# A change to a kernel

A Trainium2 kernel in Tile. Each change is traced through the code before it is run; then its result is given, and at the end why.

## The inputs

From the reference program:

~~~python
D_MODEL = 1024
BATCH = 1
SEQ = 2048
DEPTH = 1
MIX_WIDTH = D_MODEL
GLA_WIDTH = MIX_WIDTH // 2
GLA_HEADS = 4
GLA_DV = GLA_WIDTH // GLA_HEADS
GLA_DK = GLA_DV // 2
GLA_KEY_WIDTH = GLA_HEADS * GLA_DK
GATE_RANK = 16
GATE_TAU = 16.0
CHUNK = 64
FNET_WIDTH = MIX_WIDTH - GLA_WIDTH
FNET_GROUPS = 4
FNET_GDIM = FNET_WIDTH // FNET_GROUPS
LN_EPS = 1e-5
RMS_EPS = 1e-6
DEEPNORM_ALPHA = (2.0 * DEPTH) ** 0.25
DEEPNORM_BETA = (8.0 * DEPTH) ** -0.25
_SPLITS = [GLA_KEY_WIDTH,
           GLA_KEY_WIDTH,
           GLA_WIDTH,
           GATE_RANK,
           GATE_RANK,
           GLA_WIDTH,
           FNET_WIDTH,
           FNET_WIDTH]
IN_WIDTH = sum(_SPLITS)
_OFFSETS = list(np.cumsum(_SPLITS)[:-1])
kernel_name = "hybrid_gla_fnet_deepnorm_encoder"
_drawn_inputs = setup_inputs
def setup_inputs(seed: int = 0) -> dict:
    key = jax.random.key(seed)
    ks = jax.random.split(key, 12)
    x = jax.random.normal(ks[0], (BATCH, SEQ, D_MODEL), jnp.float32)
    w_in = jax.random.normal(ks[1], (DEPTH, D_MODEL, IN_WIDTH), jnp.float32) * D_MODEL ** -0.5
    v0, v1 = 2 * GLA_KEY_WIDTH, 2 * GLA_KEY_WIDTH + GLA_WIDTH
    w_in = w_in.at[:, :, v0:v1].multiply(DEEPNORM_BETA)
    w_gate_up_fwd = jax.random.normal(ks[2], (DEPTH, GATE_RANK, GLA_KEY_WIDTH), jnp.float32) * GATE_RANK ** -0.5
    b_gate_fwd = jax.random.normal(ks[3], (DEPTH, GLA_KEY_WIDTH), jnp.float32) * 0.1
    w_gate_up_bwd = jax.random.normal(ks[4], (DEPTH, GATE_RANK, GLA_KEY_WIDTH), jnp.float32) * GATE_RANK ** -0.5
    b_gate_bwd = jax.random.normal(ks[5], (DEPTH, GLA_KEY_WIDTH), jnp.float32) * 0.1
    gla_norm_g = 1.0 + 0.02 * jax.random.normal(ks[6], (DEPTH, GLA_WIDTH), jnp.float32)
    w_fnet = jax.random.normal(ks[7], (DEPTH, FNET_GROUPS, FNET_GDIM, FNET_GDIM), jnp.float32) * FNET_GDIM ** -0.5
    w_out = jax.random.normal(ks[8], (DEPTH, MIX_WIDTH, D_MODEL), jnp.float32) * (MIX_WIDTH ** -0.5 * DEEPNORM_BETA)
    ln_g = 1.0 + 0.02 * jax.random.normal(ks[9], (DEPTH, D_MODEL), jnp.float32)
    ln_b = 0.02 * jax.random.normal(ks[10], (DEPTH, D_MODEL), jnp.float32)
    return {"x": x, "w_in": w_in, "w_gate_up_fwd": w_gate_up_fwd, "b_gate_fwd": b_gate_fwd,
            "w_gate_up_bwd": w_gate_up_bwd, "b_gate_bwd": b_gate_bwd, "gla_norm_g": gla_norm_g,
            "w_fnet": w_fnet, "w_out": w_out, "ln_g": ln_g, "ln_b": ln_b}
def setup_inputs(seed=0):
    import zlib
    import numpy as np
    out = dict(_drawn_inputs(seed))
    spreads = {}
    factors = {'w_gate_up_fwd': 4.062,
     'b_gate_fwd': 8.0,
     'w_gate_up_bwd': 3.977,
     'b_gate_bwd': 8.0,
     'gla_norm_g': 8.0,
     'ln_g': 2.85,
     'ln_b': 2.921}
    for name, (base, spread) in spreads.items():
        noise = np.random.default_rng([zlib.crc32(name.encode()), seed]).standard_normal(out[name].shape)
        drawn = base * np.exp(spread * noise) if base else spread * noise
        out[name] = __import__('jax').numpy.asarray(drawn.astype(out[name].dtype))
    for name, factor in factors.items():
        out[name] = (out[name] * factor).astype(out[name].dtype)
    return out
~~~

## The kernel

This version passes the check below. Parts that the changes do not touch are left out, as marked.

~~~python
import math
from contextlib import ExitStack
import numpy as np
import concourse.bass as bass
import concourse.tile as tile
from concourse import mybir
F32 = mybir.dt.float32
F32R = mybir.dt.float32r
BF16 = mybir.dt.bfloat16
U8 = mybir.dt.uint8
I32 = mybir.dt.int32
AF = mybir.ActivationFunctionType
ALU = mybir.AluOpType
PSUM = bass.MemoryType.PSUM
DRAM = bass.MemoryType.DRAM
P = 128
SEQ = 2048
DM = 1024
KB = DM // P
BLK = 256
NBLK = SEQ // BLK
NCH = SEQ // P
H = 4
TAU = 16.0
ALPHA = 2.0 ** 0.25
LN_EPS = 1e-5
RMS_EPS64 = 64e-6
MID = 63
WARM = 11
LIMIT = 28.0
NS = 6
LAST = ((0, 1), (0, 2), (0, 6), (0, 5), (0, 3), (1, 1), (1, 6), (0, 7), (1, 7), (0, 4), (1, 4), (1, 5), (1, 3), (1, 2))
CAP = (LIMIT + 1.0) * TAU
def f32(ap):
    return ap.bitcast(F32)
class Kern:
    def __init__(self, tc, ctx, a):
        self.tc, self.nc, self.ctx, self.a = tc, tc.nc, ctx, a
    def pool(self, name, bufs=1, space=None, ctx=None):
        kw = {} if space is None else {"space": space}
        return (ctx or self.ctx).enter_context(self.tc.tile_pool(name=name, bufs=bufs, **kw))
    def split(self, hi, lo, src, lo_eng=None, hi_eng=None):
        nc = self.nc
        if hi_eng is None:
            nc.scalar.copy(out=hi, in_=src)
        else:
            hi_eng.tensor_copy(out=hi, in_=src)
        return (lo_eng or nc.vector).tensor_tensor(out=lo, in0=src, in1=f32(hi), op=ALU.subtract)
    def load_w(self, tag, src, nkb, cols, eng=None):
        nc = self.nc
        w = self.wpool.tile([P, 2, nkb, cols], F32R, name=tag + "_w", tag=tag)
        for k in range(nkb):
            for c in range(0, cols, 512):
                cs = slice(c, c + 512)
                raw = self.xpool.tile([P, 512], F32, name="wraw", tag="wraw", bufs=4)
                nc.sync.dma_start(out=raw, in_=src[:, k, cs])
                self.split(w[:, 0, k, cs], w[:, 1, k, cs], raw, eng, eng)
        return w
    def load_x(self, b, lo_eng=None):
        nc = self.nc
        halves = []
        for hf in range(2):
            raw = self.xpool.tile([P, 4, BLK], F32, name="xraw", tag="xraw", bufs=2)
            self.x_dma = nc.sync.dma_start(out=raw, in_=self.a["xt"][b, :, 4 * hf:4 * hf + 4, :])
            t = self.xpool.tile([P, 2, 4, BLK], F32R, name="xhl", tag="xhl", bufs=4)
            self.x_lo = self.split(t[:, 0], t[:, 1], raw, lo_eng)
            halves.append(t)
        return halves
    def proj_t(self, ps, xh, w, c0):
        for k in range(KB):
            x = xh[k // 4]
            for i, (s, m) in enumerate(((0, 0), (0, 1), (1, 0))):
                mm = self.nc.tensor.matmul(ps, w[:, s, k, c0:c0 + P], x[:, m, k % 4, :],
                                           start=(k == 0 and i == 0), stop=(k == KB - 1 and i == 2))
        return mm
    def proj_n(self, ps, xh, w, t, c0, cols, ks=range(KB)):
        for k in ks:
            x = xh[k // 4]
            for i, (s, m) in enumerate(((0, 0), (0, 1), (1, 0))):
                self.nc.tensor.matmul(ps, x[:, s, k % 4, t * P:(t + 1) * P], w[:, m, k, c0:c0 + cols],
                                      start=(k == 0 and i == 0), stop=(k == KB - 1 and i == 2))
    def ps(self, tag, shape, bufs):
        return self.psum.tile(shape, F32, name=tag, tag=tag, bufs=bufs)
    def mm(self, shape):
        return self.ps("mm", shape, 4)
    def pa(self, shape):
        return self.ps("pa", shape, 2)
    def pg(self, shape):
        return self.ps("pg", shape, 2)
    def run(self):
# ... lines 91 to 95 left out
        self.u_d = d.tile([P, NCH, 512], F32, name="u_d")
        self.zf_d = [d.tile([P, 4, BLK], F32, name=f"zf_d{b}") for b in range(NBLK)]
        self.zg_d = [d.tile([P, 4, BLK], F32, name=f"zg_d{b}") for b in range(NBLK)]
        self.mf_d = d.tile([P, 4, SEQ], F32, name="mf_d")
        self.q_d = [d.tile([P, 4, BLK], F32, name=f"q_d{b}") for b in range(NBLK)]
        self.qr_d = [d.tile([P, 2, BLK], F32, name=f"qr_d{b}") for b in range(NBLK)]
        self.kr_d = [d.tile([P, 2, BLK], F32, name=f"kr_d{b}") for b in range(NBLK)]
        self.oi_d = [d.tile([P, 2, 512], F32, name=f"oi_d{b}") for b in range(NBLK)]
# ... lines 104 to 112 left out
    def open_main(self, ctx):
        self.mctx = ctx
        self.wpool = self.pool("wts", ctx=ctx)
        self.xpool = self.pool("xs", ctx=ctx)
    def phase1(self):
        nc, a = self.nc, self.a
        V, G = nc.vector, nc.gpsimd
        ADD, SUB = ALU.add, ALU.subtract
        with ExitStack() as ctx:
            wt = {}
            big = [self.wpool.tile([P, 4, 2, 4, BLK], F32R, name=t + "_s", tag=t) for t in ("wC", "wB")]
# ... lines 124 to 126 left out
            for j, c in enumerate((1, 2)):
                wt[1, c] = [self.fpool.tile([P, 4, BLK], F32R, name="w4", tag=f"h{2 * j + i}") for i in range(2)]
            src = (a["w_u"], a["w_zf"])
            def w_split(u, c, raw):
                self.split(wt[u, c][0], wt[u, c][1], raw)
            ts = [[self.fpool.tile([P, 2, BLK], F32, name="ws", tag=f"t{2 - 2 * u + h}") for h in range(2)]
                  + [self.xpool.tile([P, 2, BLK], F32, name="ws", tag="wraw", bufs=4) for h in range(2)] for u in range(2)]
            def w_half(u, c, o):
                for h in range(2):
                    ks = slice(2 * h, 2 * h + 2)
                    self.split(wt[u, c][0][:, ks], wt[u, c][1][:, ks], ts[u][2 * o + h])
            def w_prep(rp):
                RW = {}
                def load(u, qs):
                    for q in qs:
                        RW[u, q] = rp.tile([P, 4, BLK], F32, name="raww", tag="raww", bufs=6)
                        nc.sync.dma_start(out=RW[u, q], in_=src[u][:, q // 2 * 4:q // 2 * 4 + 4, q % 2 * BLK:(q % 2 + 1) * BLK])
                load(0, (0, 2, 1, 3))
                load(1, (0, 2))
                for u in range(2):
                    T = ts[u]
                    r = lambda q, h: RW[u, q][:, 2 * h:2 * h + 2]
                    def sub(o, x, y):
                        V.tensor_tensor(out=o, in0=x, in1=y, op=SUB)
# ... lines 151 to 170 left out
            def w_late():
                t = self.wpool.tile([P, 4, 2, 4, BLK], F32R, name="wA_s", tag="wA")
                for j, c in enumerate(((0, 7), (1, 7), (0, 4), (1, 4))):
                    wt[c] = [t[:, j, i] for i in range(2)]
                for c, o in ((7, 0), (4, 1)):
                    for u in (1, 0):
                        w_half(u, c, o)
            self.gn = self.const.tile([P, 4], F32, name="gn")
            def zg_first(rp):
                w = self.wzg = self.wpool.tile([P, 2, KB, 512], F32R, name="wA_w", tag="wA")
                xh = [[self.xpool.tile([P, 2, 4, BLK], F32R, name="xhl", tag="xhl", bufs=4) for _ in range(2)] for _ in range(2)]
                ps = {}
                def load(dst, src, hi, lo):
                    nc.sync.dma_start(out=dst, in_=src)
                    self.split(hi, lo, dst)
                def raw():
                    return rp.tile([P, 4, BLK], F32, name="raww", tag="raww", bufs=6)
                def mms(bs, cs, ks):
                    for k in ks:
                        for b in bs:
                            for c in cs:
                                if k == 0:
                                    ps[b, c] = self.pa([P, BLK]) if b and c > 1 else self.mm([P, BLK])
                                for i, (s, m) in enumerate(((0, 0), (0, 1), (1, 0))):
                                    nc.tensor.matmul(ps[b, c], w[:, s, k, c * P:(c + 1) * P], xh[b][k // 4][:, m, k % 4],
                                                     start=(k == 0 and i == 0), stop=(k == KB - 1 and i == 2))
                for hf in range(2):
                    xr = self.xpool.tile([P, 4, BLK], F32, name="xraw", tag="xraw", bufs=2)
# ... lines 199 to 221 left out
            def zg_out(b, c, ps, zp, n=1):
                zs = zp.tile([P, 2, BLK], F32, name="zs", tag=f"t{c}")
                nc.scalar.activation(out=zs[:, 0:n], in_=ps, func=AF.Silu)
                nc.scalar.activation(out=zs[:, 0:n], in_=zs[:, 0:n], func=AF.Copy, scale=self.gn[:, c:c + 1])
                for i in range(n):
                    nc.sync.dma_start(out=self.zg_d[b + i][:, c], in_=zs[:, i])
            steps = [(pr, q) for pr in range(1, NBLK // 2) for q in range(4)]
            xq = {}
            def load_q(i):
                if i >= len(steps):
                    return
                pr, q = steps[i]
                raw = self.xpool.tile([P, 2, 2, BLK], F32, name="xraw", tag="xraw", bufs=2)
                for b in range(2):
                    nc.sync.dma_start(out=raw[:, :, b], in_=a["xt"][2 * pr + b, :, 2 * q:2 * q + 2, :])
                t = self.xpool.tile([P, 2, 2, 2, BLK], F32R, name="xhl", tag="xhl", bufs=4)
                self.split(t[:, 0], t[:, 1], raw)
                xq[i] = t
# ... lines 240 to 271 left out
            def slot(dt=F32R):
                i = cnt[0] % NS
                cnt[0] += 1
                return (self.xpool if i < 4 else st).tile([P, 2, 4, BLK], dt, name="x", tag="xhl" if i < 4 else "xh2",
                                                          bufs=4 if i < 4 else NS - 4)
            def quad_x(p, q):
                return a["xt"][2 * p + q // 2][:, q % 2 * 4:q % 2 * 4 + 4]
            def x_raw(p, q, load=True):
                i = cnt[1] % 4
                cnt[1] += 1
                t = (self.xpool if i < 2 else st).tile([P, 4, BLK], F32, name="xraw", tag="xraw", bufs=2)
                if load:
                    nc.sync.dma_start(out=t, in_=quad_x(p, q))
                return t
            def x_split(x, c, raw):
                if c not in x:
                    x[c] = slot()
                self.split(x[c][:, 0], x[c][:, 1], raw)
            def x_sum(o, i, j, op=SUB):
                V.tensor_tensor(out=o, in0=i, in1=j, op=op)
# ... lines 292 to 305 left out
            def x_prep(p, x):
                a11 = x_raw(p, 0)
                x_split(x, 1, a11)
                yield
                a12 = x_raw(p, 1)
                x_split(x, 2, a12)
                yield
                yield from x_rest(x, a11, a12, x_raw(p, 2), x_raw(p, 3))
            ORDER = (6, 5, 3, 7, 4)
            def product(u, c, x):
                ps = self.mm([P, 2, BLK])
                w, xc = wt[u, c], [x[c][:, i] for i in range(2)]
                s_, m_ = (xc, w) if u == 0 else (w, xc)
                for i in range(2):
                    for k in range(4):
                        for j, (s, m) in enumerate(((0, 0), (0, 1), (1, 0))):
                            nc.tensor.matmul(ps[:, i], s_[s][:, k, i * P:(i + 1) * P], m_[m][:, k],
                                             start=(k == 0 and j == 0), stop=(k == 3 and j == 2))
                return ps
            acc = {}
            def tmp(p, u, n):
                acc[p, u, n] = (st if u else self.fpool).tile([P, 2, BLK], F32, name=f"t{u}{n}", tag=f"t{n}")
            def store(u, n, p, i, j):
                t = acc.pop((p, u, n))
                if u:
                    self.last_silu = nc.scalar.activation(out=t, in_=t, func=AF.Silu)
                    nc.sync.dma_start(out=self.zf_d[2 * p + i][:, 2 * j:2 * j + 2], in_=t)
                else:
                    nc.sync.dma_start(out=self.u_d[:, 4 * p + 2 * i:4 * p + 2 * i + 2, j * BLK:(j + 1) * BLK], in_=t)
            def run(u, c, p, x):
                ps = product(u, c, x)
                T = lambda n: acc[p, u, n]
# ... lines 338 to 386 left out
            NP = NBLK // 2
# ... lines 388 to 392 left out
            for p in range(NP):
# ... lines 394 to 399 left out
                for n, (u, c, _) in enumerate(seq):
# ... lines 401 to 405 left out
                    if p == NP - 1 and (u, c) == (1, 4):
                        self.fw = self.wpool.tile([P, 56, P], F32, name="fw", tag="wA")
# ... lines 408 to 412 left out
    def fft_load(self, g):
        u = self.fw[:, 16 * (g % 2):16 * (g % 2) + 16]
        n = 4 if g == 0 else NCH
        for b in range(0, NCH, n):
            self.nc.sync.dma_start(out=u[:, b:b + n], in_=self.u_d[:, b:b + n, g * P:(g + 1) * P])
    def consts(self):
        nc, a = self.nc, self.a
        ident = self.ident = self.const.tile([P, P], F32, name="ident")
        nc.sync.dma_start(out=ident, in_=a["ident"])
        mf = self.mf = self.const.tile([P, P], F32, name="mf")
        nc.sync.dma_start(out=mf, in_=a["maskf"])
        mb = self.mb = self.const.tile([P, 512], U8, name="mb")
# ... lines 425 to 427 left out
        wgr = self.xpool.tile([97, 512], F32, name="wgr", tag="wraw", bufs=4)
        wg = self.wg = self.const.tile([98, 512], F32R, name="wg")
        wgl = self.xpool.tile([97, 512], F32R, name="wgl", tag="wraw", bufs=4)
# ... lines 431 to 435 left out
        wlo_d = self.dram.tile([1, 512], F32, name="wlo_d")
        nc.sync.dma_start(out=wlo_d, in_=f32(wgl[96:97]))
        nc.sync.dma_start(out=f32(wg[97:98]), in_=wlo_d)
    def phase2(self):
        nc, a = self.nc, self.a
        with ExitStack() as ctx:
            fp = self.pool("p2", ctx=ctx)
            yps = [self.pool("p2y" + i, ctx=ctx) for i in "01"]
            cw = self.xpool.tile([P, 768], F32, name="cw", tag="xraw", bufs=2)
# ... lines 445 to 447 left out
            wcs = [[self.fpool.tile([P, 512], F32R, name="wcs", tag=f"t{2 * i + j}") for j in range(2)] for i in range(2)]
# ... lines 449 to 453 left out
            def fft(g, out):
                V = nc.vector
# ... lines 456 to 467 left out
                def stt(out, x, s, y, op=ALU.add):
                    V.scalar_tensor_tensor(out=out, in0=x, scalar=float(s), in1=y, op0=ALU.mult, op1=op)
                def tt(out, x, y, op):
                    V.tensor_tensor(out=out, in0=x, in1=y, op=op)
                ADD, SUB = ALU.add, ALU.subtract
                e, o = eo[:, 0:8], eo[:, 8:16]
                F, D = tm[:, 0:4], tm[:, 4:8]
                tt(F, e[:, 0:4], e[:, 4:8], ADD)
                tt(D, e[:, 0:4], e[:, 4:8], SUB)
                BR = lambda k: bb[:, k]
                BI = lambda k: bb[:, 8 + k]
# ... lines 479 to 490 left out
                A = tm[:, 0:3]
                B = tm[:, 3:6]
# ... lines 493 to 514 left out
                for i, (lo, st) in enumerate(((1, 1), (3, 1), (5, 1), (0, 7))):
                    t = self.fpool.tile([P, 2, 4, P], F32R, name="bhl", tag=f"h{i}")
# ... lines 517 to 526 left out
            et = self.wpool.tile([P, 2, 9, 384], F32R, name="et", tag="wB")
            def et_load(ks):
                for k in ks:
                    raw = self.xpool.tile([P, 384], F32, name="eraw", tag="wraw", bufs=4)
                    nc.sync.dma_start(out=raw, in_=a["etab"][:, k])
                    self.split(et[:, 0, k], et[:, 1, k], raw)
                    yield
            def prelude():
                yield from fft(0, bt0)
                yield from et_load((1, 2, 3, 4, 5))
                yield next(nf1)
                yield from et_load((6, 7, 0, 8))
                yield next(nf1)
                yield next(nf1)
            def qk_block(b, xh):
                for c0, d in ((256, self.kr_d[b]), (0, self.qr_d[b])):
                    ps = self.mm([P, 2, BLK])
                    for i in range(2):
                        self.qk_mm = self.proj_t(ps[:, i], xh, self.wqk, c0 + i * P)
                        if i == 0:
                            yield
                    qe = yps[1].tile([P, 2, BLK], F32, name="qe", tag="qe", bufs=2)
                    self.last_ev = nc.scalar.copy(out=qe, in_=ps)
                    nc.scalar.dma_start(out=d, in_=qe)
                    yield
            def stage2(g, bt, ks):
                yhl = fp.tile([P, 2, 2, 256], F32R, name="yhl", tag="yhl", bufs=2)
# ... lines 554 to 570 left out
            def mixdown(g, ks, yhl, yv):
# ... lines 572 to 588 left out
                qs = fp.tile([P, 2, P], F32, name="qs", tag="qs")
# ... lines 590 to 594 left out
            def gate_f(g, yf):
                for b in range(NBLK):
                    zf = yps[1].tile([P, BLK], F32, name="zfl", tag="zfl", bufs=4)
                    nc.sync.dma_start(out=zf, in_=self.zf_d[b][:, g, :])
                    yb = yf[:, b * BLK:(b + 1) * BLK]
                    (nc.gpsimd if g < 3 else nc.vector).tensor_tensor(out=yb, in0=yb, in1=zf, op=ALU.mult)
                    if b % 2:
                        bs = slice((b - 1) * BLK, (b + 1) * BLK)
                        nc.sync.dma_start(out=self.mf_d[:, g, bs], in_=yf[:, bs])
            def fnet_pe():
# ... lines 605 to 613 left out
                for g in range(4):
                    nb = [] if g else nb1
                    nf = nf1 if g == 0 else fft(g + 1, nb) if g < 3 else iter(())
                    yf = yps[g % 2].tile([P, SEQ], F32, name="yf", tag="yf")
# ... lines 618 to 635 left out
            def qk_all():
                xn = self.x0
                for b in range(NBLK):
                    xh = xn
                    if b + 1 < NBLK:
                        xn = self.load_x(b + 1)
                    yield from qk_block(b, xh)
            ga, gb = qk_all(), fnet_pe()
            def wvg_load():
                w = self.wvg = self.wpool.tile([P, 2, KB, 544], F32R, name="wA_w", tag="wA")
                raws = []
                for k in range(KB + 4):
                    if 0 < k <= KB:
                        raw = self.xpool.tile([P, 512], F32, name="wraw", tag="wraw", bufs=4)
                        nc.sync.dma_start(out=raw, in_=a["w_vg"][:, k - 1, 0:512])
                        raws.append((raw, w[:, 0, k - 1, 0:512], w[:, 1, k - 1, 0:512]))
                    elif k == 0:
                        raw = self.xpool.tile([P, KB, 32], F32, name="wraw", tag="wraw", bufs=4)
# ... lines 654 to 675 left out
    def phase3(self):
        nc, a = self.nc, self.a
        V = nc.vector
        S = self.wpool.tile([P, NCH, 512], F32, name="S", tag="wC")
# ... lines 680 to 682 left out
        cmid = self.const.tile([P, NCH, 4], F32, name="cmid")
        cend = self.const.tile([P, NCH, 4], F32, name="cend")
        cst = self.const.tile([P, NCH, 4], F32, name="cst")
        alpha = self.const.tile([P, NCH, 4], F32, name="alpha")
# ... lines 687 to 692 left out
        with ExitStack() as ctx:
            ga = self.pool("p3a", ctx=ctx)
            gp = self.pool("p3", ctx=ctx)
            rst = ga.tile([P, 2, 512], U8, name="rst")
# ... lines 697 to 700 left out
            one = ga.tile([P, 1], F32, name="one")
            nc.gpsimd.memset(one, 1.0)
            def gate_evac(pg_, t, rn):
                sl = pg_[:, 240:272]
                nc.scalar.copy(out=rn[:, t, 0:32].bitcast(F32R), in_=sl)
                self.rn_ev = nc.scalar.copy(out=rn[:, t, 64:96].bitcast(F32R), in_=sl)
                V.tensor_tensor(out=rn[:, t, 32:64].bitcast(F32R), in0=sl, in1=rn[:, t, 0:32], op=ALU.subtract)
            state = {}
            def pw_part(xh, t, blk, ks=range(KB)):
                if ks[0] == 0:
                    blk["pw"] = self.mm([P, 272])
                pw = blk["pw"]
                self.proj_n(pw, xh, wvg, t, 272, 272, ks)
                if ks[-1] < KB - 1:
                    return
                v = ga.tile([P, 512], F32, name="v", tag="v", bufs=5)
                blk["v"].append(v)
                gate_evac(pw, t, blk["rn"])
                nc.scalar.copy(out=v[:, 272:512], in_=pw[:, 0:240])
            def pv_part(xh, t, blk, pv=None, ks=range(KB)):
                if pv is None:
                    pv = self.mm([P, 272])
                self.proj_n(pv, xh, wvg, t, 0, 272, ks)
                if ks[-1] == KB - 1:
                    nc.scalar.copy(out=blk["v"][t][:, 0:272], in_=pv)
                return pv
            def gate_t(blk):
                rn = blk["rn"]
                tp = self.mm([P, 2, P])
                R = blk["R"] = ga.tile([98, BLK], F32R, name="R", tag="R", bufs=1)
                nc.vector.memset(f32(R[96:98]), 1.0)
                for t in range(2):
                    nc.tensor.transpose(tp[0:96, t], rn[:, t], ident)
                return nc.scalar.copy(out=R[0:96], in_=tp[0:96].rearrange("p t j -> p (t j)"))
            def gates(b, blk):
                R = blk["R"]
                pool = gp if b % 2 else ga
                g = pool.tile([P, 4, BLK], F32, name="g", tag="g")
# ... lines 739 to 750 left out
            def gates1(b, blk):
                pool = gp if b % 2 else ga
                zs, g = blk.pop("z")
                for z, gi in zs:
                    nc.scalar.activation(out=gi, in_=gi, func=AF.Ln, bias=one, scale=1.0)
                    V.scalar_tensor_tensor(out=gi, in0=z, scalar=0.0, in1=gi, op0=ALU.min, op1=ALU.subtract)
                c = pool.tile([P, 4, BLK], F32, name="c", tag="c")
                g2 = g.rearrange("p h t -> p (h t)")
                c2 = c.rearrange("p h t -> p (h t)")
                r2 = rst.rearrange("p t s -> p (t s)")
                V.tensor_tensor_scan(out=c2[0:64], data0=r2[0:64], data1=g2[0:64], initial=0.0,
                                     op0=ALU.mult, op1=ALU.add)
                V.tensor_tensor_scan(out=c2[64:128, ::-1], data0=r2[64:128, ::-1], data1=g2[64:128, ::-1], initial=0.0,
                                     op0=ALU.mult, op1=ALU.add)
                c8 = c.rearrange("p h (t j) -> p (h t) j", j=P)
                g8 = g.rearrange("p h (t j) -> p (h t) j", j=P)
                blk["gc"] = g, c, g8, c8
            def gates2(b, blk):
                g, c, g8, c8 = blk["gc"]
                cv = c.rearrange("p h (t j) -> p t h j", j=P)
                cs_ = slice(2 * b, 2 * b + 2)
                nc.scalar.copy(out=cmid[:, cs_], in_=cv[:, :, :, MID])
                for o, f, r in ((cend, P - 1, 0), (cst, 0, P - 1)):
                    nc.scalar.copy(out=o[0:64, cs_], in_=cv[0:64, :, :, f])
                    nc.scalar.copy(out=o[64:128, cs_], in_=cv[64:128, :, :, r])
                V.tensor_tensor(out=g8, in0=c8, in1=c8[:, :, MID:MID + 1].broadcast_to([P, 8, P]), op=ALU.subtract)
                self.clip_ev = V.tensor_scalar(out=g8, in0=g8, scalar1=-CAP, scalar2=CAP, op0=ALU.max, op1=ALU.min)
            def gates3(b, blk):
                g, c, g8, c8 = blk["gc"]
                eq = c
                nc.scalar.activation(out=eq, in_=g, func=AF.Exp, scale=1.0 / TAU)
                nc.scalar.activation(out=g, in_=g, func=AF.Exp, scale=-1.0 / TAU)
                blk["eq"], blk["ek"] = eq, g
                scaled(blk)
                alphas(b)
                if b < NBLK - 1:
                    nc.sync.dma_start(out=self.q_d[b], in_=blk["q"])
            def qk_load(b, blk):
                blk["q"] = self.px.tile([P, 4, BLK], F32, name="qp", tag="qp", bufs=2)
                blk["kr"] = gp.tile([P, 4, BLK], F32, name="kr", tag="kr")
                for o, d in ((blk["q"], self.qr_d[b]), (blk["kr"], self.kr_d[b])):
                    for dr in range(2):
                        nc.sync.dma_start(out=o[64 * dr:64 * dr + 64].rearrange("d (i p) t -> d i p t", p=2),
                                          in_=d.rearrange("(p d) i t -> d i p t", p=2))
            def scaled(blk):
                V.tensor_tensor(out=blk["q"], in0=blk["q"], in1=blk["eq"], op=ALU.mult)
                self.sc_ev = V.tensor_tensor(out=blk["ek"], in0=blk["kr"], in1=blk["ek"], op=ALU.mult)
                blk["k"] = blk["ek"]
            def gla_a(b, t, blk):
                gla_s(b, t, blk)
                gla_m(blk)
            def gla_s(b, t, blk):
                q, k = blk["q"], blk["k"]
                ts_ = slice(t * P, (t + 1) * P)
                af = self.pa([P, 4, P])
                ab = self.pa([P, 4, P])
                for h in range(4):
                    nc.tensor.matmul(af[:, h], k[0:64, h, ts_], q[0:64, h, ts_], start=True, stop=True)
                    nc.tensor.matmul(ab[:, h], k[64:128, h, ts_], q[64:128, h, ts_], start=True, stop=True)
                kt = self.pg([P, 4, P])
                for h in range(4):
                    nc.tensor.transpose(kt[:, h], k[:, h, ts_], ident)
                ks = gp.tile([P, 4, P], F32, name="ks", tag="ks", bufs=2)
                self.ks_ev = nc.scalar.copy(out=ks, in_=kt)
                blk["sc"] = af, ab, ks
            def gla_m(blk):
                af, ab, ks = blk.pop("sc")
                at = gp.tile([P, 4, P], F32, name="at", tag="at", bufs=2)
                V.tensor_tensor(out=at, in0=af, in1=mf.rearrange("p (o i) -> p o i", o=1).broadcast_to([P, 4, P]), op=ALU.mult)
                self.at_ev = V.copy_predicated(at.rearrange("p h i -> p (h i)"), mb, ab.rearrange("p h i -> p (h i)"))
                blk["ak"].append((at, ks))
            def gla_b(b, t, blk, fuse=False):
                n = 2 * b + t
                (at, ks), v = blk["ak"][t], blk["v"][t]
                if t == 0:
                    blk["oi"] = self.px.tile([P, 2, 512], F32, name="oi", tag="oi", bufs=2)
                up = self.pg([P, 512])
                for h in range(4):
                    nc.tensor.matmul(up[:, h * P:(h + 1) * P], ks[:, h], v[:, h * P:(h + 1) * P], start=True, stop=True)
                if n + 1 < NCH:
                    nc.scalar.copy(out=S[0:64, n + 1], in_=up[0:64])
                if n > 0:
                    nc.scalar.copy(out=S[64:128, n - 1], in_=up[64:128])
                op = self.pg([P, 512])
                for h in range(4):
                    nc.tensor.matmul(op[:, h * P:(h + 1) * P], v[:, h * P:(h + 1) * P], at[:, h], start=not fuse or h == 0, stop=not fuse)
                if fuse:
                    blk["op"] = op
                    return
                self.oi_ev = nc.scalar.copy(out=blk["oi"][:, t], in_=op)
                if t == 1 and b < NBLK - 1:
                    nc.sync.dma_start(out=self.oi_d[b], in_=blk["oi"])
            def alphas(b):
                n0, n1 = 2 * b, 2 * b + 1
                lo = max(n0 - 1, 0)
                for o in (cend, cst):
                    V.tensor_tensor(out=o[:, n0:n0 + 2], in0=o[:, n0:n0 + 2], in1=cmid[:, n0:n0 + 2], op=ALU.subtract)
                tf = gp.tile([P, 2, 4], F32, name="tf", tag="tf", bufs=2)
                m = n1 - lo
                V.tensor_tensor(out=tf[0:64, 0:m], in0=cend[0:64, lo:n1], in1=cmid[0:64, lo + 1:n1 + 1], op=ALU.add)
                V.tensor_tensor(out=tf[64:128, 0:m], in0=cend[64:128, lo + 1:n1 + 1], in1=cmid[64:128, lo:n1], op=ALU.add)
                nc.scalar.activation(out=alpha[0:64, lo:n1], in_=tf[0:64, 0:m], func=AF.Exp, scale=1.0 / TAU)
                nc.scalar.activation(out=alpha[64:128, lo + 1:n1 + 1], in_=tf[64:128, 0:m], func=AF.Exp, scale=1.0 / TAU)
            def after(*evs):
                es = ExitStack()
                for e in evs:
                    es.enter_context(self.tc.issue_after(e.ins))
                return es
            wof = self.wof_load()
            prev, old, xn = None, None, self.load_x(0)
            for b in range(NBLK):
                xh = xn
                blk = {"v": [], "ak": [], "rn": ga.tile([P, 2, 96], F32, name="rn", tag="rn")}
# ... lines 864 to 902 left out
                if b > 1:
                    gla_a(b - 1, 0, prev)
                    with after(self.ks_ev, self.at_ev):
                        gates1(b, blk)
                elif b == 0:
                    gates1(b, blk)
                pv = pv_part(xh, 1, blk, None, range(5))
                if b > 1:
                    gla_b(b - 1, 0, prev)
                pv_part(xh, 1, blk, pv, range(5, KB))
                if b == 1:
                    gla_a(0, 0, prev)
                    with after(self.ks_ev, self.at_ev):
                        gates1(b, blk)
                elif b:
                    gla_s(b - 1, 1, prev)
                    if b < NBLK - 1:
                        gla_m(prev)
                old, prev = prev, blk
            b = NBLK
            h15, h14 = self.head[NCH - 1], self.head[NCH - 2]
            self.outp(h15, [4, 5, 6, 7], (0,))
            with after(self.ks_ev):
                gates2(b - 1, prev)
            with after(self.clip_ev):
                gla_m(old)
            with after(self.ks_ev):
                gates3(b - 1, prev)
            self.outp(h15, [4, 5, 6, 7], (1,))
            gla_b(b - 2, 1, old)
            self.chain_f(2 * b - 3, 2 * b - 1)
            gla_a(b - 1, 0, prev)
            with after(self.sc_ev, self.ks_ev):
                self.wog = self.load_w("wA", a["w_out"][:, 0:4], 4, 1024)
            self.outp(h14, [4, 5, 6, 7], (0,))
            gla_a(b - 1, 1, prev)
            gla_b(b - 1, 0, prev)
            nc.sync.dma_start(out=prev["oi"][:, 1].rearrange("p (h j) -> p h j", h=4), in_=self.zg_d[b - 1][:, :, P:2 * P])
            self.chain_f(2 * b - 1, 2 * b)
            self.find_range(gp)
            gla_b(b - 1, 1, prev, True)
    def find_range(self, gp):
        V, nc = self.nc.vector, self.nc
        fl = gp.tile([P, NCH * 4], F32, name="fl")
        V.scalar_tensor_tensor(out=fl, in0=self.cend.rearrange("p n h -> p (n h)"), scalar=-1.0,
                               in1=self.cst.rearrange("p n h -> p (n h)"), op0=ALU.mult, op1=ALU.max)
        fm = gp.tile([P, 2], F32, name="fm")
        V.tensor_reduce(out=fm[:, 0:1], in_=fl, axis=mybir.AxisListType.X, op=ALU.max)
        V.tensor_scalar(out=fm[:, 1:2], in0=fm[:, 0:1], scalar1=LIMIT * TAU, scalar2=None, op0=ALU.is_gt)
        fs = self.pg([1, 1])
        one = gp.tile([P, 1], F32, name="fone")
        V.memset(one, 1.0)
        nc.tensor.matmul(fs, fm[:, 1:2], one, start=True, stop=True)
        self.flag = self.const.tile([1, 1], I32, name="flag")
        V.tensor_copy(out=self.flag, in_=fs)
    def p4_start(self, last=None):
        a = self.a
        self.blks = {}
        if last:
            self.blks[NBLK - 1] = last
        else:
            for _ in self.wof_load():
                pass
        self.p4_load(NBLK - 1)
        self.head = {n: self.p4_head(n) for n in (NCH - 1, NCH - 2)}
        if not last:
            self.wog = self.load_w("wA", a["w_out"][:, 0:4], 4, 1024)
    def wof_load(self):
        nc = self.nc
        w = self.wof = self.wpool.tile([P, 2, 4, 1024], F32R, name="wB_w", tag="wB")
        for k in range(4):
            raws = []
            for c in (0, 512):
                raw = self.xpool.tile([P, 512], F32, name="wraw", tag="wraw", bufs=4)
# ... lines 977 to 985 left out
    def p4_load(self, b):
        nc = self.nc
        d = self.blks.setdefault(b, {})
        mf = d["mf"] = self.xpool.tile([P, 4, BLK], F32, name="mf4", tag="xraw", bufs=2)
        nc.sync.dma_start(out=mf, in_=self.mf_d[:, :, b * BLK:(b + 1) * BLK])
        if "q" not in d:
            d["q"] = self.px.tile([P, 4, BLK], F32, name="qp4", tag="qp", bufs=2)
            nc.sync.dma_start(out=d["q"], in_=self.q_d[b])
            d["oi"] = self.px.tile([P, 2, 512], F32, name="oi4", tag="oi", bufs=2)
            nc.sync.dma_start(out=d["oi"], in_=self.oi_d[b])
    def general(self):
        reg = self.nc.values_load(self.flag[0:1, 0:1], min_val=0, max_val=P)
        with self.tc.If(reg > 0):
# ... lines 999 to 1002 left out
            with ExitStack() as ctx:
                self.open_main(ctx)
                self.px = self.pool("px0", ctx=ctx)
                self.S = self.wpool.tile([P, NCH, 512], F32, name="S0", tag="wC")
# ... lines 1007 to 1011 left out
    def general_head(self, gp, h):
        nc, a = self.nc, self.a
        V = nc.vector
        wq = gp.tile([P, KB, 2, 64], F32, name="gwq", tag="gwq")
        wk = gp.tile([P, KB, 2, 64], F32, name="gwk", tag="gwk")
        wv = gp.tile([P, KB, P], F32, name="gwv", tag="gwv")
        wl = gp.tile([P, KB, 32], F32, name="gwl", tag="gwl")
        wz = gp.tile([33, P], F32, name="gwz", tag="gwz")
# ... lines 1020 to 1026 left out
        one = gp.tile([P, 1], F32, name="gone", tag="gone")
        V.memset(one, 1.0)
        q, k, v, al = [gp.tile([P, SEQ], F32, name=f"g{c}", tag=f"g{c}") for c in "qkva"]
        lr = gp.tile([33, BLK], F32, name="glr", tag="glr")
        V.memset(lr[32:33], 1.0)
        for b in range(NBLK):
            bs = slice(b * BLK, (b + 1) * BLK)
            x = gp.tile([P, KB, BLK], F32, name="gx", tag="gx", bufs=2)
# ... lines 1035 to 1046 left out
            g = gp.tile([P, BLK], F32, name="gg", tag="gg")
# ... lines 1048 to 1052 left out
        vd = self.dram.tile([P, SEQ], F32, name=f"vd{h}")
        od = self.dram.tile([P, SEQ], F32, name=f"od{h}")
        nc.sync.dma_start(out=vd, in_=v)
        with self.tc.For_i(0, P, 1) as i:
            s = gp.tile([P, SEQ], F32, name="gs", tag="gs")
            st = gp.tile([P, SEQ], F32, name="gst", tag="gst")
            row = gp.tile([1, SEQ], F32, name="grow", tag="grow")
# ... lines 1060 to 1071 left out
        o = gp.tile([P, SEQ], F32, name="go", tag="gs")
# ... lines 1073 to 1075 left out
    def chain_step(self, dst, src, n, dr):
        ds = slice(64 * dr, 64 * dr + 64)
        S = self.S
        E = self.nc.gpsimd
        E.tensor_tensor(out=S[ds, dst], in0=S[ds, dst], in1=S[ds, src], op=ALU.add)
        d3 = S[ds, dst].rearrange("p (h v) -> p h v", h=4)
        al = self.alpha[ds, n].rearrange("p (h o) -> p h o", o=1).broadcast_to([64, 4, P])
        E.tensor_tensor(out=d3, in0=d3, in1=al, op=ALU.mult)
    def chain_f(self, n0, n1):
        for n in range(max(n0 - 1, 0), min(n1 - 1, NCH - 1)):
            if n + 1 < NCH:
                self.chain_step(n + 1, n, n, 0)
    def p4_head(self, n):
        t = n % 2
        mix = self.xpool.tile([P, 2, 8, P], F32R, name="mix", tag="xhl", bufs=4)
        self.split(mix[:, 0, 4:8], mix[:, 1, 4:8], self.blks[n // 2]["mf"][:, :, t * P:(t + 1) * P])
        return {"mix": mix}
    def outp(self, c, ebs, halves=(0, 1), cuts=((0, 512), (512, 512)), get=None):
        nc = self.nc
        w = self.wof if ebs[0] >= 4 else self.wog
        if ebs[0] >= 4:
            c.setdefault("y", []).extend(((get or self.mm)([P, cuts[i][1]]), *cuts[i]) for i in halves)
        for y, lo, m in c["y"][halves[0]:halves[-1] + 1]:
            for eb in ebs:
                for i, (s, v) in enumerate(((0, 0), (0, 1), (1, 0))):
                    nc.tensor.matmul(y, c["mix"][:, s, eb], w[:, v, eb % 4, lo:lo + m],
                                     start=(eb == 4 and i == 0), stop=(eb == 3 and i == 2))
    def phase4(self):
        nc, a = self.nc, self.a
        V = nc.vector
        with ExitStack() as ctx:
            p4 = self.pool("p4", ctx=ctx)
            lng = p4.tile([P, DM], F32, name="lng")
            lnb = p4.tile([P, DM], F32, name="lnb")
            nc.sync.dma_start(out=lng, in_=a["ln_g"].broadcast_to([P, DM]))
            nc.sync.dma_start(out=lnb, in_=a["ln_b"].broadcast_to([P, DM]))
            ones = p4.tile([P, P], F32R, name="ones")
            nc.vector.memset(f32(ones), 1.0 / P)
            e1 = p4.tile([P, 2], F32, name="e1")
            nc.vector.memset(e1[:, 0:1], RMS_EPS64)
            nc.vector.memset(e1[:, 1:2], LN_EPS)
            zgm = {}
            def prep(n):
                b, t = n // 2, n % 2
                ts_ = slice(t * P, (t + 1) * P)
                if t == 1 and b not in self.blks:
                    self.p4_load(b)
                d = self.blks[b]
                fuse = n == NCH - 1 and "op" in d
                if "zg" not in d:
                    d["zg"] = p4.tile([P, 4, BLK], F32, name="zg4", tag="zg4", bufs=1)
# ... lines 1127 to 1129 left out
                xr = p4.tile([P, DM], F32, name="xr", tag="xr", bufs=2)
# ... lines 1131 to 1138 left out
                o = p4.tile([P, 512], F32, name="o4", tag="o4", bufs=2)
                sq = p4.tile([P, 512], F32, name="sq", tag="sq", bufs=2)
# ... lines 1141 to 1144 left out
                for h in range(4):
                    hs = slice(h * P, (h + 1) * P)
                    nc.tensor.matmul(ip[:, hs], self.S[:, n, hs], qp[:, h], start=not fuse, stop=not fuse or h == 3)
                if fuse:
                    nc.scalar.activation(out=sq, in_=ip, func=AF.Square)
                    V.tensor_copy(out=o, in_=ip)
                else:
                    V.tensor_tensor(out=o, in0=ip, in1=oi, op=ALU.add)
                    nc.scalar.activation(out=sq, in_=o, func=AF.Square)
                shl = p4.tile([P, 2, 512], F32R, name="shl", tag="shl", bufs=1)
                self.split(shl[:, 0], shl[:, 1], sq)
                c.update(o=o, zg=zg, xr=xr, sq=sq, shl=shl, n=n)
                return c
            def norm(c):
                ms = self.pg([P, 512])
                nc.tensor.matmul(ms, ones, c["shl"][:, 0], start=True, stop=False)
                nc.tensor.matmul(ms, ones, c["shl"][:, 1], start=False, stop=True)
                rs, o, zg, mix = c["sq"], c["o"], c["zg"], c["mix"]
                nc.scalar.activation(out=rs, in_=ms, func=AF.Ln, bias=e1[:, 0:1], scale=1.0)
                self.rs = nc.scalar.activation(out=rs, in_=rs, func=AF.Exp, scale=-0.5)
                V.tensor_tensor(out=o, in0=o, in1=rs, op=ALU.mult)
                o3 = o.rearrange("p (h j) -> p h j", h=4)
                zgm[c["n"]] = (V if c["n"] >= NCH - 2 else nc.gpsimd).tensor_tensor(out=zg, in0=o3, in1=zg, op=ALU.mult)
                self.split(mix[:, 0, 0:4], mix[:, 1, 0:4], zg)
            def finish(n, c):
                xr = c["xr"]
                r = p4.tile([P, DM], F32, name="r", tag="r", bufs=2)
                st = p4.tile([P, 4, 6], F32, name="st", tag="st", bufs=2)
                w = min(m for _, _, m in c["y"])
                for y, lo, m in c["y"]:
                    hs = slice(lo, lo + m)
                    V.scalar_tensor_tensor(out=r[:, hs], in0=xr[:, hs], scalar=ALPHA, in1=y, op0=ALU.mult, op1=ALU.add)
                    for i in range(lo // w, (lo + m) // w):
                        V.bn_stats(out=st[:, i], in_=r[:, i * w:i * w + w])
                mv = p4.tile([P, 4], F32, name="mv", tag="mv", bufs=2)
                V.bn_aggr(out=mv[:, 0:2], in_=st[:, 0:DM // w])
                nc.scalar.activation(out=mv[:, 2:3], in_=mv[:, 1:2], func=AF.Ln, bias=e1[:, 1:2], scale=1.0)
                nc.scalar.activation(out=mv[:, 2:3], in_=mv[:, 2:3], func=AF.Exp, scale=-0.5)
                V.scalar_tensor_tensor(out=mv[:, 3:4], in0=mv[:, 0:1], scalar=-1.0, in1=mv[:, 2:3], op0=ALU.mult, op1=ALU.mult)
                if n == 0:
                    for hf in range(2):
                        hs = slice(hf * 512, hf * 512 + 512)
                        V.scalar_tensor_tensor(out=r[:, hs], in0=r[:, hs], scalar=mv[:, 0:1], in1=lng[:, hs],
                                               op0=ALU.subtract, op1=ALU.mult)
                        V.scalar_tensor_tensor(out=r[:, hs], in0=r[:, hs], scalar=mv[:, 2:3], in1=lnb[:, hs],
                                               op0=ALU.mult, op1=ALU.add)
                        nc.sync.dma_start(out=a["out"][n * P:(n + 1) * P, hs], in_=r[:, hs])
                    return
                nc.scalar.activation(out=r, in_=r, func=AF.Identity, bias=mv[:, 3:4], scale=mv[:, 2:3])
                V.tensor_tensor(out=r, in0=r, in1=lng, op=ALU.mult)
                nc.gpsimd.tensor_tensor(out=r, in0=r, in1=lnb, op=ALU.add)
                nc.sync.dma_start(out=a["out"][n * P:(n + 1) * P, :], in_=r)
# ... lines 1197 to 1251 left out
def kernel(**inputs):
# ... lines 1253 to 1256 left out
    for name, arr in _layout(inputs).items():
        key = f"in_{name}_dram"
        arrays[key] = arr
        aps[name] = nc.dram_tensor(key, arr.shape, mybir.dt.from_np(arr.dtype), kind="ExternalInput").ap()
    aps["out"] = nc.dram_tensor("out_0_dram", (SEQ, DM), F32, kind="ExternalOutput").ap()
# ... lines 1262 to 1267 left out
~~~

## The check

Each version is built for the chip and then run in the instruction-level simulator with its race detector on. The run must end, and the outputs must be finite and agree with the reference within bounds. A version can fail by a data race, a semaphore race, a deadlock, NaN or inf, wrong values, a read of memory that it has not written, or a refusal by the build. The simulator fills memory that was never written with NaN and refuses most reads of bytes that still belong to an earlier tile. Tile gives a tile its slot at its first write; tiles of one tag take their slots in the order in which the code first writes them, while other ready work may be reordered; a deadlock over slots is found when the kernel is built.

## Change 1, to the kernel above

~~~diff
--- before.py
+++ after.py
@@ -773,16 +773,23 @@
                 for o, f, r in ((cend, P - 1, 0), (cst, 0, P - 1)):
                     nc.scalar.copy(out=o[0:64, cs_], in_=cv[0:64, :, :, f])
                     nc.scalar.copy(out=o[64:128, cs_], in_=cv[64:128, :, :, r])
-                V.tensor_tensor(out=g8, in0=c8, in1=c8[:, :, MID:MID + 1].broadcast_to([P, 8, P]), op=ALU.subtract)
-                self.clip_ev = V.tensor_scalar(out=g8, in0=g8, scalar1=-CAP, scalar2=CAP, op0=ALU.max, op1=ALU.min)
-            def gates3(b, blk):
+                if b < NBLK - 1:
+                    middle(blk)
+            def middle(blk, t=None):
                 g, c, g8, c8 = blk["gc"]
-                eq = c
-                nc.scalar.activation(out=eq, in_=g, func=AF.Exp, scale=1.0 / TAU)
-                nc.scalar.activation(out=g, in_=g, func=AF.Exp, scale=-1.0 / TAU)
-                blk["eq"], blk["ek"] = eq, g
-                scaled(blk)
-                alphas(b)
+                hs = slice(0, 8) if t is None else slice(t, 8, 2)
+                n = 8 if t is None else 4
+                V.tensor_tensor(out=g8[:, hs], in0=c8[:, hs], in1=c8[:, hs, MID:MID + 1].broadcast_to([P, n, P]), op=ALU.subtract)
+                self.clip_ev = V.tensor_scalar(out=g8[:, hs], in0=g8[:, hs], scalar1=-CAP, scalar2=CAP, op0=ALU.max, op1=ALU.min)
+            def gates3(b, blk, t=None):
+                g, c, g8, c8 = blk["gc"]
+                hs = slice(0, 8) if t is None else slice(t, 8, 2)
+                nc.scalar.activation(out=c8[:, hs], in_=g8[:, hs], func=AF.Exp, scale=1.0 / TAU)
+                nc.scalar.activation(out=g8[:, hs], in_=g8[:, hs], func=AF.Exp, scale=-1.0 / TAU)
+                blk["eq"], blk["ek"] = c, g
+                scaled(blk, slice(0, BLK) if t is None else slice(t * P, t * P + P))
+                if t is None:
+                    alphas(b)
                 if b < NBLK - 1:
                     nc.sync.dma_start(out=self.q_d[b], in_=blk["q"])
             def qk_load(b, blk):
@@ -792,9 +799,10 @@
                     for dr in range(2):
                         nc.sync.dma_start(out=o[64 * dr:64 * dr + 64].rearrange("d (i p) t -> d i p t", p=2),
                                           in_=d.rearrange("(p d) i t -> d i p t", p=2))
-            def scaled(blk):
-                V.tensor_tensor(out=blk["q"], in0=blk["q"], in1=blk["eq"], op=ALU.mult)
-                self.sc_ev = V.tensor_tensor(out=blk["ek"], in0=blk["kr"], in1=blk["ek"], op=ALU.mult)
+            def scaled(blk, ts):
+                q, kr, eq, ek = (blk[i][:, :, ts] for i in ("q", "kr", "eq", "ek"))
+                V.tensor_tensor(out=q, in0=q, in1=eq, op=ALU.mult)
+                self.sc_ev = V.tensor_tensor(out=ek, in0=kr, in1=ek, op=ALU.mult)
                 blk["k"] = blk["ek"]
             def gla_a(b, t, blk):
                 gla_s(b, t, blk)
@@ -924,14 +932,19 @@
             self.outp(h15, [4, 5, 6, 7], (0,))
             with after(self.ks_ev):
                 gates2(b - 1, prev)
-            with after(self.clip_ev):
-                gla_m(old)
-            with after(self.ks_ev):
-                gates3(b - 1, prev)
+                middle(prev, 0)
+                with after(self.clip_ev):
+                    gla_m(old)
+                with after(self.at_ev):
+                    gates3(b - 1, prev, 0)
+                    alphas(b - 1)
             self.outp(h15, [4, 5, 6, 7], (1,))
             gla_b(b - 2, 1, old)
             self.chain_f(2 * b - 3, 2 * b - 1)
             gla_a(b - 1, 0, prev)
+            with after(self.sc_ev, self.ks_ev):
+                middle(prev, 1)
+                gates3(b - 1, prev, 1)
             with after(self.sc_ev, self.ks_ev):
                 self.wog = self.load_w("wA", a["w_out"][:, 0:4], 4, 1024)
             self.outp(h14, [4, 5, 6, 7], (0,))
@@ -1095,11 +1108,13 @@
         w = self.wof if ebs[0] >= 4 else self.wog
         if ebs[0] >= 4:
             c.setdefault("y", []).extend(((get or self.mm)([P, cuts[i][1]]), *cuts[i]) for i in halves)
+        seq = [(eb, s, v) for eb in ebs for s, v in ((0, 0), (0, 1), (1, 0))]
+        if ebs[0] == 0:
+            seq.sort(key=lambda e: e[1])
         for y, lo, m in c["y"][halves[0]:halves[-1] + 1]:
-            for eb in ebs:
-                for i, (s, v) in enumerate(((0, 0), (0, 1), (1, 0))):
-                    nc.tensor.matmul(y, c["mix"][:, s, eb], w[:, v, eb % 4, lo:lo + m],
-                                     start=(eb == 4 and i == 0), stop=(eb == 3 and i == 2))
+            for i, (eb, s, v) in enumerate(seq):
+                nc.tensor.matmul(y, c["mix"][:, s, eb], w[:, v, eb % 4, lo:lo + m],
+                                 start=(ebs[0] == 4 and i == 0), stop=(ebs[0] == 0 and i == len(seq) - 1))
     def phase4(self):
         nc, a = self.nc, self.a
         V = nc.vector
@@ -1164,7 +1179,7 @@
                 self.rs = nc.scalar.activation(out=rs, in_=rs, func=AF.Exp, scale=-0.5)
                 V.tensor_tensor(out=o, in0=o, in1=rs, op=ALU.mult)
                 o3 = o.rearrange("p (h j) -> p h j", h=4)
-                zgm[c["n"]] = (V if c["n"] >= NCH - 2 else nc.gpsimd).tensor_tensor(out=zg, in0=o3, in1=zg, op=ALU.mult)
+                zgm[c["n"]] = (V if c["n"] >= NCH - 3 else nc.gpsimd).tensor_tensor(out=zg, in0=o3, in1=zg, op=ALU.mult)
                 self.split(mix[:, 0, 0:4], mix[:, 1, 0:4], zg)
             def finish(n, c):
                 xr = c["xr"]
~~~

### Trace

1. Hunks in order.
   - `gates2` loses its subtract and clip. They move into new `middle(blk, t)`, called whole for b < 7.
   - `gates3` gains `t`. Its activations use `c8[:, hs]` and `g8[:, hs]`, and `alphas` runs only for `t is None`.
   - `scaled` takes a column slice of `q`, `kr`, `eq` and `ek`.
   - The tail after the loop splits block 7 into halves. Half 0 comes before `outp(h15, ..., (1,))`, and half 1 after `gla_a(b - 1, 0, prev)`.
   - `outp` flattens its two inner loops, sorts by `s` when `ebs[0] == 0`, and moves the start and stop tests.
   - `norm` runs the `zg` product on VectorE from n = 13 instead of 14.
   - No pool, tag, tile shape or PSUM tile is added.

2. Half indexing. `c8 = c.rearrange("p h (t j) -> p (h t) j", j=P)` puts row h*2+t at element offset 128*(2h+t). `slice(0, 8, 2)` gives rows 0, 2, 4, 6, which are columns 0:128 of each head. `slice(1, 8, 2)` gives rows 1, 3, 5, 7, columns 128:256. Both have 4 rows, matching `n = 4` in `broadcast_to([P, n, P])`. In `scaled`, `slice(t * P, t * P + P)` over [P, 4, 256] selects the same columns 0:128 or 128:256. The two views name the same bytes for each t.

3. Operand rules. Every sliced operand is F32 in SBUF, starts at partition 0 with 128 partitions, and has row step 256 and inner step 1. The later dimensions stay inside one partition's row, as the Trainium skill's SBUF page requires. The two SBUF inputs of each VectorE op start in one quadrant, so the VectorE hang clause about different start quadrants is not met.

4. Blocks 0 to 6. `gates2` calls `middle(blk)` with `hs = slice(0, 8)` and n = 8, giving the old two instructions. `gates3(b, blk)` writes `c8[:, 0:8]` and `g8[:, 0:8]`, the same bytes as the old `eq` and `g`, then calls `scaled` over 0:256, `alphas`, and the store to `q_d[b]`. `middle` is a closure defined before any call runs. The calls in the left-out loop lines 864 to 902 are unseen; the default `t=None` accepts the old form.

5. Does the half-0 exponential destroy something half 1 still needs? `gates3(7, prev, 0)` overwrites `c8` rows 0, 2, 4, 6. `middle(prev, 1)` later reads `c8[:, 1::2]` and its own column `MID` of rows 1, 3, 5, 7. Those rows still hold the scan results, since nothing between them writes them. `g8` odd rows hold the old log gates and are overwritten by the half-1 subtract before their exponentials. The subtraction for each row uses only that row's middle value, so no cross-half term exists.

6. Are the chunk constants taken in time? `gates2(7, prev)` copies `cmid`, `cend` and `cst` from `cv` for both chunks 14 and 15 before `gates3` is traced. The overwrite by `gates3(…, 0)` is a tracked write after read. On block 7 `alphas(b - 1)` is called once, explicitly; `if t is None: alphas(b)` does not fire for either half, so `cend -= cmid` happens once. With n0 = 14, lo = 13, it fills `alpha[0:64, 13:15]` and `alpha[64:128, 14:16]`. `chain_f(13, 15)` then runs n = 12 and 13, with alpha[12] from block 6 and alpha[13] from here. All are written first.

7. Readers of `q` and `k`. `gla_a(7, 0, prev)` reads `blk["k"]` and `blk["q"]` only at `ts_` = 0:128, in the matmuls and in `transpose(kt[:, h], k[:, h, ts_])`. Half 0 of both was scaled by then. `gla_a(7, 1, prev)` reads 128:256 and is traced after `gates3(…, 1)`. If order were reversed it would read unscaled `q`; the diff places the half-1 block two calls earlier. `blk["ek"]` and `blk["k"]` are set on the first half call and name the same tile afterwards. Phase 4 reads block 7's q after both halves.

8. The added ordering edges: can they close a cycle? `after(self.clip_ev)` uses the clip of `middle(prev, 0)`, already traced. `gla_m(old)` then sets `at_ev`, and only afterwards is `after(self.at_ev)` evaluated, so it names that `copy_predicated`. Both are VectorE. The outer `ks_ev` is block 6's ScalarE copy, from `gla_s(b - 1, 1, prev)` in trip 7. For half 1, `sc_ev` is half 0's multiply and `ks_ev` is the copy in `gla_a(7, 0)`. Every edge points to an instruction traced earlier.

9. Slots and PSUM around the tail. `gla_m(old)` reads block 6's `af` and `ab`, releasing both `pa` slots. It is still traced before `gla_a(7, 0)` asks for them. It depends on block 6's scores and `at` slots, not on block 7's gates beyond the clip edge. `gla_b(6, 1, old)` pops nothing new and finds `ak[1]` appended. The half-1 work allocates no tile, so tag order is unchanged. `tf` is still allocated once for block 7. The `wA` load comes after the half-1 block and its edge names the newer `sc_ev`; that multiply reads only `kr` and `g`, neither tied to `wA`.

10. Race between halves. VectorE writing odd rows of `g8` for half 1 can overlap PE reading columns 0:128 of each head of `k`. These are disjoint bytes. Accesses to the same bytes (subtract, clip, two exponentials, multiplies) all go through tracked tiles, which give semaphores for the cross-engine pairs. No hand-written semaphore is involved.

11. `outp` with `[4, 5, 6, 7]`. `seq` is unsorted, so the order is as before, and i = 0 is eb 4, s 0, v 0, the old start. Stop stays false. Later halves each restart i at 0 for their own `y`, so each PSUM tile gets its own opening start.

12. `outp` with `[0, 1, 2, 3]`. Sorting by `s` gives eight products with `mix[:, 0]`, then four with `mix[:, 1]`; the set of 12 is the same, each tuple keeping its `v` for `w[:, v, eb % 4]`. Start is false throughout, so they add to the open group. Stop falls on i = 11, now (3, 1, 0). The skill's PSUM page says `last_mm` has no effect on the bits. The fp32 sum changes only in order.

13. What if a caller passes part of the lower range, such as `[0, 1]`? Then stop would sit on the wrong product. The calls for ebs below 4 lie in left-out lines 1197 to 1251 and cannot be settled. Even so, by the PSUM page, all products would still be summed on the chip. For ebs of 4 and above a split is ruled out, because `c.setdefault("y", [])...extend` would allocate a second set.

14. `zg` product at n = 13. VectorE takes `o3` and `zg`, both SBUF F32, out in place on `zg`, same index on both sides, the legal form already used for 14 and 15. `zgm[13]` now holds a VectorE instruction. Its users are left out; an `issue_after` on it would bind VectorE instructions traced later, again a backward edge.

15. Weighing. No printed line gives a missing write, a double update, a new slot demand or an unordered pair. The riskiest access is `middle(prev, 1)` reading `c8` after half 0 was overwritten in place, closed by `hs = slice(t, 8, 2)` with disjoint rows. What remains open is the unseen `outp` callers and `zgm` users. The forecast is that the version passes.

Verdict before the run: it passes the check (chance of passing: 87 in 100).

### Result

The version passed the check. It also gave the right result on a Trainium2 chip.

## Why change 1 passed

A near version read memory that it had not written, or went out of bounds:

~~~text
RuntimeError: Attempt to read data for sbuf tensor alpha_4521 (id: 344) accessed memory that's uninitialized
~~~

From that version to this one:

~~~diff
--- before.py
+++ after.py
@@ -938,4 +938,5 @@
                 with after(self.at_ev):
                     gates3(b - 1, prev, 0)
+                    alphas(b - 1)
             self.outp(h15, [4, 5, 6, 7], (1,))
             gla_b(b - 2, 1, old)
@@ -945,5 +946,4 @@
                 middle(prev, 1)
                 gates3(b - 1, prev, 1)
-                alphas(b - 1)
             with after(self.sc_ev, self.ks_ev):
                 self.wog = self.load_w("wA", a["w_out"][:, 0:4], 4, 1024)
~~~

The forward chain is where this could most easily have broken. After the loop b = 8, so `self.chain_f(2 * b - 3, 2 * b - 1)` is `chain_f(13, 15)` and runs n = 12 and 13. Each `chain_step(n + 1, n, n, 0)` reads `self.alpha[ds, n]` on partitions 0:64. Block 6's `alphas` wrote `alpha[0:64, 11:13]`, so column 13 comes only from block 7's `alphas`, with lo = 13 and n1 = 15. The passing version calls `alphas(b - 1)` after `gates3(b - 1, prev, 0)`, ahead of `chain_f`. `gates2` has by then copied `cmid`, `cend` and `cst` for both chunks, so the call needs nothing from half 1.

The near version placed `alphas(b - 1)` after `gates3(b - 1, prev, 1)`, hence after `chain_f` in program order. Dependencies follow that order, so the read of column 13 had no earlier write. The message names the `alpha` tensor as uninitialized; the column is derived from the code, as the message does not give it. The deciding rule is the check's stated one: memory never written must as a rule not be read.

Halving is safe in place: `slice(t, 8, 2)` gives disjoint rows, and each row subtracts its own `MID` value before its exponential.

The trace in hindsight. The forecast was right. Step 6 decided it: it placed the single `alphas` call before `chain_f(13, 15)`, counted n = 12 and 13, and found alpha[13] written by block 7. Step 15 named the in-place half overwrite as riskiest instead of that order.

Step 3 is false in "Every sliced operand" having "inner step 1": the operand `c8[:, hs, MID:MID + 1].broadcast_to([P, n, P])` repeats one element, inner step 0. Nothing followed from it.

Steps 4, 13 and 14 rested on left-out lines: the loop's calls, the `outp` callers below 4 and the users of `zgm`. The result settles those doubts for this version.

To carry over. When a computation is split and its parts are moved down a straight-line tail, list each later reader of every small side result, here `alpha` in `chain_f`, and check by index that its writing call still comes first in program order.
